# A change to a kernel

A Trainium2 kernel in Tile. Each change is traced through the code before it is run; then its result is given, and at the end why.

## The inputs

From the reference program:

~~~python
D_MODEL = 1024
BATCH = 1
SEQ = 512
DEPTH = 1
N_META = 16
D_FF = 2816
RET_HEADS = 4
RET_DK = 256
RET_DV = 512
RET_CHUNK = 128
ATT_HEADS = 8
ATT_DH = 128
IDX_HEADS = 8
IDX_DH = 64
TOPK_MAX = 256
DSA_QBLOCK = 32
ROPE_THETA = 10000.0
EPS = 1e-6
RET_QK = RET_HEADS * RET_DK
RET_V = RET_HEADS * RET_DV
ATT_W = ATT_HEADS * ATT_DH
IDX_Q = IDX_HEADS * IDX_DH
IN_SPLITS = (RET_QK, RET_QK, RET_V, RET_V, ATT_W, ATT_W, ATT_W, IDX_Q, IDX_DH, IDX_HEADS, D_MODEL, D_MODEL)
D_IN = sum(IN_SPLITS)
kernel_name = 'hybrid_retention_dsa_macaron'
_drawn_inputs = setup_inputs
def setup_inputs(seed: int = 0) -> dict:
    key = jax.random.key(seed)
    ks = jax.random.split(key, 16)
    f32 = jnp.float32
    def dense(k, fan_in, fan_out):
        return jax.random.normal(k, (DEPTH, fan_in, fan_out), f32) * fan_in ** -0.5
    def gain(k, shape):
        return 1.0 + 0.02 * jax.random.normal(k, shape, f32)
    return {
        'x': jax.random.normal(ks[0], (BATCH, SEQ, D_MODEL), f32),
        'meta_tokens': jax.random.normal(ks[1], (N_META, D_MODEL), f32),
        'ffn1_norm': gain(ks[2], (DEPTH, D_MODEL)),
        'ffn1_w_gate': dense(ks[3], D_MODEL, D_FF),
        'ffn1_w_up': dense(ks[4], D_MODEL, D_FF),
        'ffn1_w_down': dense(ks[5], D_FF, D_MODEL),
        'mix_norm': gain(ks[6], (DEPTH, D_MODEL)),
        'w_in': dense(ks[7], D_MODEL, D_IN),
        'w_ret_out': dense(ks[8], RET_V, D_MODEL),
        'w_att_out': dense(ks[9], ATT_W, D_MODEL),
        'w_mix_out': dense(ks[10], D_MODEL, D_MODEL),
        'ffn2_norm': gain(ks[11], (DEPTH, D_MODEL)),
        'ffn2_w_gate': dense(ks[12], D_MODEL, D_FF),
        'ffn2_w_up': dense(ks[13], D_MODEL, D_FF),
        'ffn2_w_down': dense(ks[14], D_FF, D_MODEL),
        'final_norm': gain(ks[15], (D_MODEL,)),
    }
def setup_inputs(seed=0):
    import zlib
    import numpy as np
    out = dict(_drawn_inputs(seed))
    spreads = {}
    factors = {'ffn1_norm': 5.001, 'mix_norm': 3.563, 'ffn2_norm': 7.467, 'final_norm': 2.86}
    for name, (base, spread) in spreads.items():
        noise = np.random.default_rng([zlib.crc32(name.encode()), seed]).standard_normal(out[name].shape)
        drawn = base * np.exp(spread * noise) if base else spread * noise
        out[name] = __import__('jax').numpy.asarray(drawn.astype(out[name].dtype))
    for name, factor in factors.items():
        out[name] = (out[name] * factor).astype(out[name].dtype)
    return out
~~~

## The kernel

This version passes the check below. Parts that the changes do not touch are left out, as marked.

~~~python
import math
from contextlib import ExitStack
import numpy as np
import concourse.bass as bass
import concourse.tile as tile
from concourse import mybir
from concourse.masks import make_identity
from concourse._compat import with_exitstack
F32 = mybir.dt.float32
F32R = mybir.dt.float32r
AF = mybir.ActivationFunctionType
ALU = mybir.AluOpType
PSUM = bass.MemoryType.PSUM
DRAM = bass.MemoryType.DRAM
P = 128
D = 1024
KD = D // P
S = 512
NM = 16
T = S + NM
# ... lines 21 to 28 left out
DV = 512
AH = 8
# ... lines 31 to 37 left out
OFF_RQ, OFF_RK, OFF_RV, OFF_RG = 0, 1024, 2048, 4096
# ... lines 39 to 68 left out
def kernel_body(ctx: ExitStack, tc: tile.TileContext, x, meta, g1, wg1, wu1, wd1, gm,
# ... lines 70 to 73 left out
    wg1, wu1, wd1, w_in = wg1[0], wu1[0], wd1[0], w_in[0]
# ... lines 75 to 77 left out
    def pool(name, bufs=1, space=None, side=None):
# ... lines 79 to 81 left out
        return tc.tile_pool(name=name, bufs=bufs, reuse_waits="tile", **kw)
    cpool = ctx.enter_context(tc.tile_pool(name="cpool", bufs=1))
    xpool = ctx.enter_context(tc.tile_pool(name="xpool", bufs=1))
    wpool = ctx.enter_context(tc.tile_pool(name="wpool", bufs=2))
    dpool = ctx.enter_context(tc.tile_pool(name="dpool", bufs=1, space=DRAM))
# ... lines 87 to 104 left out
        raw = wpool.tile([P, 2048], F32, tag="raw", name="raw", bufs=2)
# ... lines 106 to 133 left out
        def next(self):
            i = self.at
            self.at += 1
            j = i % self.step
            if j == 0:
                n = min(self.step, self.n - i) * P
                c = self.c0 + i * P
                self.raw = load_w(self.src[: self.nk * P, c : c + n], self.nk, n)
            return split_w(self.raw[:, :, j * P : (j + 1) * P])
    xs_now = {}
    def new_x(k, at=0):
# ... lines 145 to 150 left out
    REAL = slice(NM, T)
# ... lines 152 to 156 left out
    tp = {}
    def tmp():
        if tp.get("make"):
            return tp["make"]()
        return tp["pool"].tile([P, T], F32, tag="tmp", name="tmp", bufs=tp["bufs"])
# ... lines 162 to 200 left out
    R = cpool.tile([P, T], F32, name="R", tag="R", bufs=2)
    late = {}
    ssum2 = cpool.tile([P, T], F32, name="ssum2", tag="ssum2")
# ... lines 204 to 212 left out
    wx = dpool.tile([4, P, 8, S], F32, name="wx")
# ... lines 214 to 217 left out
    wrows1, wrows = (w[F0 * P : F1 * P, :].rearrange("(k two p) c -> two p k c", two=2, p=P) for w in (wd1, wd2))
    BLOCK_SUMS = ((1, 2, 1, ALU.add), (2, 0, 2, ALU.subtract), (0, 1, 0, ALU.subtract), (3, 3, 0, ALU.subtract))
    BLOCKS = ((0, C1), (1, C2), (0, C2), (1, C1))
# ... lines 221 to 233 left out
    def steps_through(steps, ahead=None):
# ... lines 235 to 268 left out
    class Sevens:
# ... lines 270 to 273 left out
        def wsum(self):
            return self.sums.tile([P, 4 * self.n], F32, tag="wsum", name="wsum", bufs=2)
# ... lines 276 to 389 left out
        def pair_steps(self, f, soon):
# ... lines 391 to 403 left out
            def take_up(i, ps, other):
# ... lines 405 to 407 left out
                tiles = u.rearrange("p (a b) t -> p a (b t)", a=2)
# ... lines 409 to 435 left out
    if True:
# ... lines 437 to 465 left out
        half = (slice(0, D // 2), slice(D // 2, D))
# ... lines 467 to 477 left out
        first_raw = [wpool.tile([P, 2048], F32, tag="raw", name="raw", bufs=2)[:, : KD * P]
                     .rearrange("p (k c) -> p k c", k=KD) for _ in range(2)]
        lo, hi = slice(0, 4), slice(4, 8)
        for cs, ks in zip(half, (lo, hi)):
# ... lines 482 to 491 left out
        def turned(h, ks):
# ... lines 493 to 528 left out
        tp.update(pool=st_pool, bufs=3)
        gap(fp, GAP1)
        sums = fp.tile([P, 5], F32, tag="sums", name="sums")
# ... lines 532 to 631 left out
        tp.update(pool=nrms.enter_context(pool("nrm", 1, side="right")), bufs=3)
        with tc.manual_schedule(engines=BUSY):
# ... lines 634 to 647 left out
            ts = s1.spare("h", "t")
# ... lines 649 to 666 left out
            ts = s1.spare("h", "t")
# ... lines 668 to 678 left out
        def down(f0, nf, taken_by, order=range(KD), load=load_w):
            raws = {}
            steps = []
            for c in order:
# ... lines 683 to 687 left out
                def run(w, lower, c=c):
                    ps = [s1.bank("psd")[:, :TH] for _ in range(2)]
                    mm3([(ps[0], one), (ps[1], two)], w, lambda k: s1.hid[f0 + k], nf)
                    lower()
                    s1.catch_up()
                    for p_, sl in zip(ps, (one, two)):
                        nc.vector.scalar_tensor_tensor(hT[c][:, sl], p_, 0.5, hT[c][:, sl], ALU.mult, ALU.add)
                    taken_by(c)
                    s1.next_sum4()
# ... lines 697 to 726 left out
        def one_row(tag):
            return cpool.tile([P, T], F32, tag=tag, name="hraw", bufs=2 if tag == "R" else 1)
        def spill1(f, u):
            k = (f - F0) // 2
            all4 = hidp.tile([P, 2, TX], F32, tag=turn(room_tags), name="ts")[:, :, :T].rearrange("p a (b t) -> p a b t", b=2)
            ts = [all4[:, i // 2, i % 2] for i in range(4)]
# ... lines 733 to 738 left out
        blocks = {}
# ... lines 740 to 750 left out
            t = hidp.tile([P, S], F32, tag="wq", name="wq")
# ... lines 752 to 779 left out
        def product1(tag, src, which, pool_of, taken, onto=None):
            steps, ws = [], []
            for j in range(4):
# ... lines 783 to 786 left out
                            wpool.tile([P, 2048], F32, tag="raw", name="raw", bufs=2)
# ... lines 788 to 801 left out
                def run(w, lower, j=j, d=d):
                    if j == 0 and onto is None:
                        streams[tag] = [unit[pool_of].tile([P, S], F32, tag="bank", name=f"ps{tag}")[:, :TH] for _ in range(4)]
                    if (tag, j) == ("Q", 0):
                        ahead[0] = 4
                    pss = streams[onto or tag]
                    h, l = (d["xp"][:, i] for i in range(2))
                    first, last = j == 0 and onto is None, j == 3
                    parts = [finish(*i) for i in FINISHED.get((tag, j), ())]
                    begun = 2 - len(parts)
                    for c in range(4):
                        for k in range(2):
                            for i, (a, m) in enumerate(((w[0], h), (w[0], l), (w[1], h))):
                                nc.tensor.matmul(pss[c], a[:, k, c * P : (c + 1) * P], m[:, k, :],
                                                 start=first and k == 0 and i == 0, stop=last and k == 1 and i == 2,
                                                 skip_group_check=onto is not None)
                        if c == 0:
                            lower()
                        if last:
                            taken(c, pss[c])
                        if c == 1:
                            s1.catch_up()
                        if 0 <= c - begun < len(parts):
                            parts[c - begun][0]()
                        if 0 <= c - 2 - begun < len(parts):
                            parts[c - 2 - begun][1]()
# ... lines 828 to 835 left out
        def begin_sums(c):
            if c == 0:
                late["R"] = cpool.tile([P, T], F32, name="R2", tag="R", bufs=2)
# ... lines 839 to 848 left out
        steps = down(0, 4, keep_sums)
# ... lines 850 to 897 left out
                nc.vector.scalar_tensor_tensor(hT[k], hT[k], gains[:, 1, k : k + 1], late["R"], ALU.mult, ALU.mult)
        bq = {(r, c): hT4[r - 1][:, :, (first, second)[c - 1]] for r in (1, 2) for c in (1, 2)}
        ts = {}
# ... lines 901 to 911 left out
        def early_step(i):
# ... lines 913 to 917 left out
            def run(w, lower):
                if i == 0:
                    enter_mixer()
                if i > 6:
                    outs, ps = halves(mm_tile("psrk"))
                elif i == 4:
                    ps = mm_tile("psik")[:, :S]
                    outs = [(ps, sl)]
                else:
                    ps = sm_tile("psiq" if i < 4 else "psrq")[:, : sl.stop - sl.start]
                    outs = [(ps, sl)]
                mm3(outs, w, xs, KD)
                early_ps[i] = ps
                lower()
                beside[i]()
# ... lines 933 to 971 left out
        def bring():
            for i, (at, width, n) in enumerate(((ret_k, 576, T), (ret_q, S, S))):
                t = hall(i, "rqk")
                at.extend(tuple(t[:, (2 * j + i) * width :][:, :n] for j in range(2)) for i in range(2))
            for i in range(2):
                nc.sync.dma_start(ret_k[i][0].bitcast(F32), fk[i])
                nc.sync.dma_start(ret_q[i][0].bitcast(F32), fs[:, 1 + i, :])
                tables.append(out_tile())
                nc.sync.dma_start(tables[i], rope[2, i])
# ... lines 981 to 1001 left out
        class Values:
# ... lines 1003 to 1012 left out
            def sums(self, n, j):
# ... lines 1014 to 1029 left out
            def leave(self, i, half, r):
                nc.gpsimd.dma_start(vst[2 * self.u + i, :, :, 2 * half : 2 * half + 2, :].rearrange("p c b d -> p c (b d)"),
# ... lines 1032 to 1036 left out
            def last_tokens(self):
                ps = sm_tile("psvl")
                for i, qs in enumerate((("11", "12"), ("21", "22"))):
# ... lines 1040 to 1052 left out
            def steps(self, nxt, beside):
# ... lines 1054 to 1056 left out
                def step(i):
                    n, name, bank_ = self.PRODUCTS[i // 2]
                    j, onto = i % 2 * 2, i // 2 in (2, 4, 5, 6)
                    def pre():
                        if i in early_sums:
                            self.sums(*early_sums[i])
                    def run(w, lower):
                        if i in (0, 6):
                            t_ = mm_tile(f"psv{bank_}")
                            d[bank_] = [t_[:, :S], t_[:, S:]]
                            d[bank_ + "w"] = t_
                        if i == 2:
                            d["Z"] = [sm_tile("psvZ") for _ in range(2)]
                        for t in range(2):
                            for k in range(2):
                                xh, xl = self.tokens(name, j + k, t)
                                for m, (a, b) in enumerate(((xh, w[0]), (xl, w[0]), (xh, w[1]))):
                                    nc.tensor.matmul(d[bank_][t], a, b[:, k, :], start=not onto and j + k + m == 0,
                                                     stop=j + k == 3 and m == 2, skip_group_check=onto)
                            if t == 0:
                                lower()
                        if i == 2:
                            self.last_tokens()
                        if i in (1, 5, 7):
                            d[i] = room("part")
                            nc.scalar.activation(self.by_columns(d[i]), self.by_tokens(d[bank_ + "w"]), AF.Copy)
                        if i == 3:
                            for t in range(2):
                                r = self.by_columns(d[1])[:, t]
                                nc.vector.tensor_tensor(r, d["Z"][t].rearrange("p (c d) -> p c d", c=4), r, ALU.add)
                            self.leave(0, 0, d[1])
                        if i == 9:
                            self.take("X", d[7])
                            self.leave(1, 1, d[7])
                        if i == 11:
                            self.take("Y", d[5])
                            self.leave(0, 1, d[5])
                        if i == 13:
                            r = room("part")
                            nc.scalar.activation(self.by_columns(r), self.by_tokens(d["Xw"]), AF.Copy)
                            self.leave(1, 0, r)
                        if i in beside:
                            beside[i]()
                        if nxt and i in after:
                            nxt.load(after[i])
                    return (pre, lambda: q[n][:, j : j + 2], run, XO)
                return [step(i) for i in range(14)]
        def gate_step(c0, i):
            raw = {}
            def pre():
                raw[0] = load_w(w_in[:, c0 : c0 + P], KD, P)
            def run(w, lower):
                ps = sm_tile("psgate")
                mm3([(ps, REAL)], w, xs, KD)
                lower()
                t = room("gate")[:, :S]
                nc.scalar.activation(t, ps, AF.Sigmoid)
                nc.gpsimd.dma_start(gd[i], t)
            return (pre, lambda: raw[0], run, 0)
# ... lines 1116 to 1121 left out
        blocks["now"] = bring_two(0) + bring_first(0)
        pool_order(wx1[3, :, 0, :], wrows1[1][:, 0, C1])
        pipe = steps_through(steps, ahead)
        with tc.manual_schedule(engines=BUSY):
# ... lines 1126 to 1151 left out
            s1.add_t(4, s1.quarter(2, 1), s1.ts[2])
            for _ in range(3):
# ... lines 1154 to 1156 left out
            for _ in range(n_busy - 8):
# ... lines 1158 to 1166 left out
            for _ in range(n_dense - n_busy - 4):
# ... lines 1168 to 1175 left out
    def rope_swap(ps, cos, sin, half, n, eng=nc.gpsimd):
        a, b = tmp(), tmp()
        av, bv = a[:, :n], b[:, :n]
        for r in range(0, P, 2 * half):
            lo, hi = slice(r, r + half), slice(r + half, r + 2 * half)
# ... lines 1181 to 1186 left out
    def index_steps():
# ... lines 1188 to 1192 left out
        for j in (3, 2, 1):
            n = P * (j + 1)
            for h0 in range(0, IH, 2):
                qh, ql = iqh[:, h0 // 2, :], iql[:, h0 // 2, :]
                qs = slice((j - 1) * P, j * P)
                pair = [sm_tile("pssc") for _ in range(2)]
                for i, (a, b) in enumerate(((qh, ikh), (qh, ikl), (ql, ikh))):
                    for ps, r in zip(pair, (0, 64)):
                        nc.tensor.matmul(ps[:, :n], a[r : r + 64, qs], b[r : r + 64, :n], start=i == 0, stop=i == 2)
                rels = [tmp() for _ in pair]
                for rel, ps in zip(rels, pair):
                    nc.scalar.activation(rel[:, :n], ps[:, :n], AF.Relu)
                for h, rel in enumerate(rels, h0):
                    nc.vector.scalar_tensor_tensor(
                        score[j], rel[:, :n], wt[:, j, h : h + 1],
                        caus[:, S - n :] if h == 0 else score[j], ALU.mult, ALU.add)
                yield
    def select_steps():
        for j in range(4):
            nc.gpsimd.memset(bias[j][:, :NM], 0.0)
        nc.gpsimd.tensor_copy(bias[0][:, NM:], caus[:, S - P :])
        for j in (3, 2, 1):
            for _ in range(TOPK // 8):
                top = bp.tile([P, 8], F32, tag="top", name="top", bufs=2)
                nc.vector.max(top, score[j])
                nc.vector.match_replace(score[j], top, score[j], MARK)
                yield
# ... lines 1220 to 1225 left out
    def tails(p, n):
        tp.update(v=stacked(p, "vtail", S), p=stacked(p, "ptail", n))
    def split_values(i, parts):
# ... lines 1229 to 1233 left out
        return [(parts[0][:, c, :], parts[1][:, c, :], tp["v"][:TR, c * P : (c + 1) * P]) for c in range(4)]
    def place_tails(i):
        for r, part in ((0, 0), (32, 0), (64, 1)):
            nc.gpsimd.dma_start(tp["v"][r : r + NM].bitcast(F32).rearrange("q (c d) -> q c d", c=4),
                                vd[i, part].rearrange("(c q) d -> q c d", q=32)[:NM])
    def split_rows(src, t, order):
        nc.scalar.activation(t[:NM], src, AF.Copy)
        at = [32 * i for i in range(1, 3) if order[i] == "h"][0]
# ... lines 1242 to 1247 stand in the diff
    def tanh_half(t, ps):
        nc.scalar.activation(t, ps, AF.Tanh, scale=0.5)
    def gate(cols, gp):
# ... lines 1251 to 1267 left out
    if True:
        TT = nc.vector.tensor_tensor
        heads = [dict(t=[], sg=[], o=[]) for _ in range(RH)]
        def bring_index():
# ... lines 1272 to 1282 left out
            for i, t in enumerate((cosi, sini)):
# ... lines 1284 to 1289 left out
            nc.sync.dma_start(caus, causal)
            for i, t in enumerate((cos, sin)):
# ... lines 1292 to 1313 left out
        def values_in(h):
# ... lines 1315 to 1319 left out
            heads[h]["vs"] = [(parts[0][:, c, :], parts[1][:, c, :], tp["v"][:TR, c * P : (c + 1) * P]) for c in range(4)]
            for low in lows:
                low()
        def rope_pieces(pa, pb, cs, sn, n, at):
# ... lines 1324 to 1328 left out
            yield
            b = new(pb, sn)
            yield
            TT(a, a, b, ALU.subtract)
            low = in_two(a, *at[0])
            yield
            a = new(pb, cs)
            yield
            b = new(pa, sn)
            yield
# ... lines 1339 to 1341 left out
            yield
            low()
            yield
        def some(steps_, n):
            for _ in range(n):
                next(steps_)
        def decayed(h):
# ... lines 1349 to 1351 left out
            for kb in range(5):
                kn = P if kb < 4 else NM
                n = S - KQ[kb]
                ps = sm_tile("psst")
                ks = slice(kb * P, kb * P + kn)
                for k in range(2):
                    for i, (a, b) in enumerate(((rk[k][0], rq[k][0]), (rk[k][0], rq[k][1]), (rk[k][1], rq[k][0]))):
                        nc.tensor.matmul(ps[:kn, :n], a[:, ks], b[:, KQ[kb] :],
                                         start=k == 0 and i == 0, stop=k == 1 and i == 2)
                t = tmp()
                u0 = UB + NM + KQ[kb] - kb * P
                TT(t[:kn, :n], ps[:kn, :n], u[:kn, u0 : u0 + n], ALU.mult)
                low()
                if kb < 4:
                    ph = rt.tile([P, wide(n)], F32R, tag=f"ph{kb}", name="ph")[:, :n]
                    pl = rt.tile([P, wide(n)], F32R, tag=f"pl{kb}", name="pl")[:, :n]
                    low = in_two(t[:, :n], ph, pl)
                    prob.append((ph, pl))
                else:
                    split_rows(t[:NM, :NM], tp["p"][:, :NM], "hlh")
            heads[h]["prob"] = prob
        def weighted(ps, vb, prob):
            for kb in range(4):
                vh, vl = (part[:, kb * P : (kb + 1) * P] for part in vb[:2])
                ph, pl = prob[kb]
                for i, (a, b) in enumerate(((vh, ph), (vh, pl), (vl, ph))):
                    nc.tensor.matmul(ps[:, KQ[kb] :], a, b, start=kb == 0 and i == 0, stop=False)
            nc.tensor.matmul(ps[:, KQ[4] :], vb[2], tp["p"][:TR, :NM], start=False, stop=True)
        def weigh(h, c):
# ... lines 1381 to 1386 left out
            if c % 2 == 0:
                d["to"] = rt.tile([P, 2, S], F32, tag="to", name="to", bufs=2)
            t = d["to"][:, c % 2, :]
# ... lines 1390 to 1399 left out
        def norm_sums(h):
# ... lines 1401 to 1405 left out
            nc.vector.tensor_scalar(ms[:, :4], col[:, :4], 1.0 / DV, EPS, ALU.mult, ALU.add)
            r = d["rcol"] = rt.tile([P, 5], F32, tag="rcol", name="rcol", bufs=2)
            nc.gpsimd.tensor_tensor(r[:, :4], ms[:, :4], mhalf[:, :4], ALU.pow)
        def norm_diag(h):
            d = heads[h]
            diag = tmp()[:, :S]
            d["diag"] = hi, lo = [tmp()[:, :S].bitcast(F32R) for _ in range(2)]
# ... lines 1413 to 1415 left out
        def norm_all(h):
            d = heads[h]
            ps = sm_tile("psn")
            for i, part in enumerate(d["diag"]):
# ... lines 1420 to 1435 left out
        def tiles(key, src, c0, n, nk=KD, width=P):
            def one(i):
                def pre():
                    if i % 2 == 0:
                        m = min(2, n - i) * width
                        raws[key, i] = load_w(src[: nk * P, c0 + i * width : c0 + i * width + m], nk, m)
                return pre, lambda: raws[key, i // 2 * 2][:, :, i % 2 * width : (i % 2 + 1) * width]
            return [one(i) for i in range(n)]
        picks = {}
        def pick(n):
            for _ in range(n):
# ... lines 1447 to 1449 left out
        def proj(name, sl, between, behind):
            def run(w, lower):
                if sl is None:
                    outs, ps = halves(mm_tile(name))
                else:
                    ps = sm_tile(name)
                    outs = [(ps, sl)]
                mm3(outs, w, xs, KD, between=between)
                lower()
                behind(ps)
            return run
        def steps_of(tiles_, runs, *how):
            return [(*t, r, 0, *how) for t, r in zip(tiles_, runs)]
        THREE = ((2, pair), (4, pair), (7, pair))
        def gates_of(h):
# ... lines 1465 to 1484 left out
            def behind_3(ps):
# ... lines 1486 to 1490 left out
                    picks["steps"] = select_steps()
                elif h == 1:
                    for _ in picks["pairs"]:
                        pass
# ... lines 1495 to 1498 left out
            sums, spread = (6, lambda: norm_sums(p)), (4, lambda: norm_all(p))
            inside = [()] * 4
            if h == 1:
                parts = [(2, lambda c=c: two_normed_parts(p, c)) for c in (0, 2)]
                inside = [((1, pair), (4, pair), sums), ((1, pair), spread, (6, pair)),
                          ((1, pair), parts[0], (4, pair), (6, pair)), ((1, pair), parts[1], (4, pair), (6, pair))]
            elif h:
                some_picks = (3, lambda: pick(1))
                inside = [(sums,), (spread,), (some_picks,), (some_picks,)]
            runs = [proj("psrg", REAL, i, b) for i, b in zip(inside, (behind_0, behind_1, behind_2, behind_3))]
            if h == 0:
                run0 = runs[0]
                def first(w, lower):
                    bring_index()
                    run0(w, lower)
                runs[0] = first
            return steps_of(tiles(("rg", h), w_in, OFF_RG + h * DV, 4), runs)
        def queries_keys(h):
            pss, p = {}, h - 1
            ropes = heads[h]["ropes"] = {}
            def q0(ps):
                pss["qa"] = ps
                if h == 1:
# ... lines 1522 to 1544 left out
            return (steps_of(tiles(("rq", h), w_in, OFF_RQ + h * DK, 2), [proj("psrq", REAL, (), q0), proj("psrq", REAL, (), q1)])
                    + steps_of(tiles(("rk", h), w_in, OFF_RK + h * DK, 2), [proj("psrk", None, (), k0), proj("psrk", None, inside, k1)]))
        def outputs(h, beside):
            def step(i):
                def run(w, lower):
                    if h == 0 and i == 0:
                        ixs.close()
                        ap = accs.enter_context(pool("acc", 1, side="right"))
                        acc_r.extend(ap.tile([P, S], F32, tag=f"accr{c}", name=f"accr{c}") for c in range(KD))
                        vr["pool"] = vrs.enter_context(pool("vraw", 1, side="right"))
                    if i == 0:
                        if h + 1 < RH:
                            new_decay(h + 1)
                            place_tails(h + 1)
                        if h + 1 < RH:
                            heads[h + 1]["raw"] = fetch_values(h + 1, vraw())
                    pss = [sm_tile("psro") for _ in range(2)]
                    rounds = [(j, 0, 4) for j in range(2)] if i else [(j, k, k + 2) for k in (0, 2) for j in range(2)]
                    for n, (j, k0, k1) in enumerate(rounds):
                        ps = pss[j]
                        mm3([(ps, slice(0, S))], [t[:, k0:k1, j * P : (j + 1) * P] for t in w],
                            lambda k: heads[h]["o"][k0 + k], k1 - k0, k0 == 0, True, k0 > 0)
                        if n == 0:
                            lower()
                            beside(i)
                        if k1 < 4:
                            continue
                        a = acc_r[2 * i + j]
                        if h == 0:
                            nc.scalar.activation(a, ps, AF.Copy)
                        else:
                            TT(a, ps, a, ALU.add)
                    if i == 3 and h + 1 < RH:
                        decayed(h + 1)
                        if h + 2 == RH:
                            attention_tables()
                        values_in(h + 1)
                return run
            how = ("dma",) if h + 1 == RH else ()
            return steps_of(tiles(("ro", h), w_ro[h * DV : (h + 1) * DV, :], 0, 4, DV // P, 2 * P),
                            [step(i) for i in range(4)], *how)
# ... lines 1586 to 1592 left out
        def attention_tables():
            for j, later in enumerate(("", "later ")):
# ... lines 1595 to 1597 left out
            for i, t in enumerate(("cos", "sin")):
# ... lines 1599 to 1616 left out
        def last_2(ps):
            first_kq.append(ps)
            low = norm_diag(p)
            pick(1)
# ... lines 1621 to 1626 stand in the diff
            n = 4 - (h == p)
            more += queries_keys(h) + gates[:n] + outputs(h - 1, beside_outputs(h - 1)) + gates[n:]
        more += steps_of(tiles("gr", w_in, OFF_GR + 2 * P, 2), [proj("psgate", REAL, (), last_0), proj("psgate", REAL, (), last_1)])
        more += steps_of(tiles("ak", w_in, OFF_AK, 1), [proj("psak", None, ((3, lambda: norm_sums(p)),), last_2)])
        more += steps_of(tiles("aq", w_in, OFF_AQ, 1), [proj("psaq", REAL, ((1, lambda: norm_all(p)), (2, lambda: two_normed_parts(p, 0)),
                                                                                  (3, lambda: two_normed_parts(p, 2))), last_3)])
        def beside_last(i):
# ... lines 1634 to 1638 left out
            if i == 2:
                for c, t in enumerate(last_gates, 2):
# ... lines 1641 to 1643 left out
        more += steps_of(tiles("gr4", w_in, OFF_GR + 4 * P, 1), [proj("psgate", REAL, (), first_kq.append)], "dma")
# ... lines 1645 to 1658 left out
        def attention_steps(kind, what, tiles_):
            def step(i, t):
                return (t[0], lambda: in_parts(t[1]()), lambda w, lower: at_step[kind](*what, i, w, lower), 0)
            return [step(i, t) for i, t in enumerate(tiles_)]
        def gate_for(kind, h):
            c = gates_left.pop(0)
            return attention_steps(kind, (h, *c), tiles(c, w_in, {"ga": OFF_GA, "gr": OFF_GR}[c[0]] + c[1] * P, 1))
        more = attention_steps("first", (), tiles(("gr", 5), w_in, OFF_GR + 5 * P, 1))
        for h in range(AH):
            if h + 1 < AH:
                for kind, c0 in (("query", OFF_AQ), ("key", OFF_AK)):
                    more += attention_steps(kind, (h,), tiles((kind, h), w_in, c0 + (h + 1) * P, 1))
                if h == 0:
                    more += gate_for("gate", h)
            else:
# ... lines 1674 to 1679 stand in the diff
        with tc.manual_schedule(engines=BUSY):
            for _ in range(4):
                next(pipe)
        dense.close()
        later.close()
        tp["make"] = None
        sel = ExitStack()
        bp = sel.enter_context(pool("bp", 1, side="right"))
        bias = [bp.tile([P, NM + P * (j + 1)], F32, tag=f"bias{j}", name=f"bias{j}") for j in range(4)]
        score = [None] + [bp.tile([P, P * (j + 1)], F32, tag=f"score{j}", name=f"score{j}") for j in range(1, 4)]
        caus = bp.tile([P, S], F32, tag="caus", name="caus")
        gap(bp, 8)
# ... lines 1692 to 1702 left out
        wt = bp.tile([P, 4, IH], F32, tag="wt", name="wt")
        rts = ExitStack()
        rt = rts.enter_context(pool("rt"))
        tp.update(pool=rt, bufs=4)
        gap(rt, 16)
        tails(rt, 64)
        ixs_at = [rt.tile([P, 2, S], F32, tag="to", name="ixs", bufs=2).rearrange("p a t -> p (a t)") for _ in range(2)]
# ... lines 1710 to 1712 left out
        ia, ib = ixs_at[0::2], ixs_at[1::2]
        ka, kb_ = tmp(), tmp()
        with tc.manual_schedule(engines=BUSY):
            while "begun" not in at_step:
                next(pipe)
            for _ in picks["steps"]:
                pass
        first_gate, = first_kq
# ... lines 1721 to 1743 stand in the diff
    with pool("ao") as ao:
# ... lines 1745 to 1751 stand in the diff
            scale = DH**-0.5
            TT, act = nc.vector.tensor_tensor, nc.scalar.activation
            kq, ad, pending = {"k": att["k"], "q": att["q"]}, {}, []
# ... lines 1755 to 1758 left out
            def rope_parts(ps, cs, sn, n):
                a, b = tmp()[:, :n], tmp()[:, :n]
                TT(a, ps, cs, ALU.mult)
                yield
                act(b[64:], ps[:64], AF.Copy)
                act(b[:64], ps[64:], AF.Copy)
                yield
                TT(b, b, sn, ALU.mult)
                TT(a, a, b, ALU.add)
                yield a
            def scores(q, k):
                done = []
                m = at.tile([P, 4, 4], F32, tag="stat", name="stat", bufs=2)
                for j in (2, 1, 0, 3):
# ... lines 1773 to 1780 left out
                    for i, (a, b) in enumerate(((q[0], k[0]), (q[0], k[1]), (q[1], k[0]))):
# ... lines 1782 to 1795 left out
            def turned(j, n, s, m):
                if "z" not in ad:
                    z = ad["z"] = hall(0, "turned", F32)[:, : 17 * P].rearrange("p (b j q) -> p b j q", j=4, q=32)
                    for i in range(3):
                        nc.gpsimd.memset(z[:, 4 * i + 5 : 16, i, :], 0.0)
                z = ad["z"]
# ... lines 1802 to 1806 left out
            def trip(h):
                z, d = ad["z"], pt[h % 2]
# ... lines 1809 to 1811 left out
                last = at.tile([NM, NM], F32, tag="last", name="last", bufs=2)
                nc.gpsimd.dma_start(last, z[P - NM :, 16, 3, NM:])
                ad["next"] = (d, last)
            def fetch(h):
# ... lines 1816 to 1823 stand in the diff
            def come_back(kbs):
                raws_, last = ad["trip"]
                lows = []
                for kb in kbs:
                    raw = raws_[kb]
                    j0 = max(kb - 1, 0)
                    v = raw.rearrange("p (a j q) -> p j a q", a=4, j=4)[:, j0:]
                    w = S - j0 * P
                    off = -(KQ[kb] - j0 * P) % 64
                    both = []
                    for c in "hl":
                        t = at.tile([P, wide(off + w)], F32R, tag=f"pt{c}{kb}", name=f"pt{c}")[:, off : off + w]
                        both.append(t.rearrange("p (j a q) -> p j a q", a=4, q=32))
                    lows.append(in_two(v, *both))
                    ad["parts"][kb] = [t.rearrange("p j a q -> p (j a q)")[:, KQ[kb] - j0 * P :] for t in both]
                if 3 in kbs:
                    t = tp["p"][:, :NM]
                    for at_ in (0, 64):
                        act(t[at_ : at_ + NM], last, AF.Copy)
                    lows.append(lambda: TT(t[32 : 32 + NM], last, t[:NM].bitcast(F32), ALU.subtract))
                return lows
            def weigh_v(h):
# ... lines 1846 to 1855 stand in the diff
                pending.clear()
# ... lines 1857 to 1864 stand in the diff
                    normed(*one_)
                lower()
                for one_ in done:
                    turned(*one_)
# ... lines 1869 to 1885 left out
            def values_raw(i):
                src = vst[i].rearrange("p c b d -> p c (b d)")
                parts = ad["values"] = [v[:, 4 * i - 16 : 4 * i - 12, :] for v in vo]
                nc.gpsimd.dma_start(parts[0], src)
            def values_parts(i):
                src, parts = vst[i].rearrange("p c b d -> p c (b d)"), ad["values"]
# ... lines 1892 to 1894 left out
                vs.extend((parts[0][:, c, :], parts[1][:, c, :], tp["v"][:TR, c * P : (c + 1) * P]) for c in range(4))
# ... lines 1896 to 1903 left out
            def query_step(h, i, w, lower):
                def query():
                    ps = ad["q"] = sm_tile("psaq")
                    mm3([(ps, REAL)], w, xs, KD)
                half_scores(h, lower, query)
            def key_step(h, i, w, lower):
                parts, ps = halves(mm_tile("psak"))
                ad["k"] = ps
                mm3(parts, w, xs, KD)
                rope_ = rope_parts(ad["q"], cos[:, REAL], sin[:, REAL], S)
# ... lines 1914 to 1929 left out
            def gate_step_(h, kind, c, i, w, lower):
                catch_up()
                ad["taken"] = gate_product(kind, c, w, lambda: sm_tile("psga"))
# ... lines 1933 to 1939 left out
            def weighed_gate(h, kind, c, i, w, lower):
                taken = gate_product(kind, c, w, lambda: sm_tile("psga"))
                if "taken" in ad:
                    ad.pop("taken")()
# ... lines 1944 to 1956 stand in the diff
                    taken()
                    lower()
                    low()
                    ad["later"] = [lower]
                else:
                    catch_up()
                    lower()
# ... lines 1964 to 1973 stand in the diff
                    values_parts(5)
                if h == 4:
                    place_tails(5)
            def out_step(i, w, lower):
# ... lines 1978 to 1985 left out
            at_step.update({"first": first_step, "query": query_step, "key": key_step, "gate": gate_step_,
                            "scored gate": scored_gate, "weighed gate": weighed_gate, "out": out_step})
            vs = []
            place_tails(4)
            with tc.manual_schedule(engines=BUSY):
# ... lines 1991 to 1997 stand in the diff
        mg = []
        with pool("ou") as ou:
            tp.update(pool=ou, bufs=3)
            for c in range(2):
# ... lines 2002 to 2005 left out
            for c in range(KD):
# ... lines 2007 to 2021 left out
                if c in doubled:
                    nc.scalar.activation(mh, t, AF.Copy, scale=0.5)
                    nc.vector.scalar_tensor_tensor(ml, t, 0.5, mh.bitcast(F32), ALU.mult, ALU.subtract)
# ... lines 2025 to 2035 stand in the diff
    hTok = [hpool.tile([P, D], F32, tag=f"hTok{b}", name=f"hTok{b}") for b in range(4)]
    ssum3 = hpool.tile([P, S], F32, tag="ssum3", name="ssum3")
    R3 = hpool.tile([P, S], F32, tag="R3", name="R3")
    s2 = Sevens(S, S, wg2, wu2)
    s2.sums = ctx.enter_context(pool("sums2", 1))
    with pool("om") as ou:
        tp.update(pool=ou, bufs=3)
# ... lines 2043 to 2071 left out
        ps0 = [sm_tile("psg") for _ in range(2)]
# ... lines 2073 to 2080 left out
        for _ in norm:
            pass
# ... lines 2083 to 2085 left out
    R = R3
    mixps.close()
    with pool("hid2") as hidp, ExitStack() as later:
# ... lines 2089 to 2096 left out
        ts, pr = s2.spare("h", "t"), s2.spare("l", "pr")
        with tc.manual_schedule(engines=BUSY):
            psus = [tile_of(w, "psu")]
            w = split_w(raw0[:, :, P:])
            st = [s2.gate_of(ps0[i], ts[:, i, :], R) for i in range(2)]
# ... lines 2102 to 2105 left out
            s2.normed(0, R)
# ... lines 2107 to 2111 left out
            s2.normed(1, R)
# ... lines 2113 to 2116 left out
            ts = s2.spare("h", "t")
            st = [s2.gate_of(pss[0], ts[:, 0, :], R)]
            s2.add_t(2, s2.quarter(2, 2), s2.ts[1])
# ... lines 2120 to 2124 left out
            st.append(s2.gate_of(pss[1], ts[:, 1, :], R))
# ... lines 2126 to 2128 left out
        def products(ps, b, k, w, j, first, last, onto=False):
            h, l = s2.hid[k]
            bs = slice(b * P, (b + 1) * P)
            for i, (a, m) in enumerate(((h, w[0]), (h, w[1]), (l, w[0]))):
                nc.tensor.matmul(ps, a[:, bs], m[:, j, :], start=first and i == 0, stop=last and i == 2,
                                 skip_group_check=onto)
        def down(f0, nf, n, taken_by):
            d = {}
            steps = []
            for at in range(n):
# ... lines 2139 to 2141 left out
                        d["raw"] = wpool.tile([P, 2048], F32, tag="raw", name="raw", bufs=2).rearrange("p (k c) -> p k c", k=4)
# ... lines 2143 to 2145 left out
                def run(w, lower, c=c, k0=k0):
                    if k0 == 0:
                        d["ps"] = [s2.bank("psd") for _ in range(4)]
                    for b in range(4):
                        for k in range(k0, k0 + 2):
                            products(d["ps"][b], b, f0 + k, w, k - k0, k == 0, k == nf - 1)
                        if b == 1:
                            lower()
                            s2.catch_up()
                    if k0 == nf - 2:
                        for b in range(4):
                            add_sums(b, slice(c * S, (c + 1) * S), d["ps"][b])
                            taken_by(b, c)
                    s2.next_sum4()
                steps.append((pre, lambda at=at: d[at], run))
            return steps, d
        def keep(b, c):
            pass
        fin = {}
        def square_sum(b, i, cs):
            junk = fin["p"].tile([P, 512], F32, tag="junk", name="junk", bufs=2)
            nc.scalar.activation(junk[:, : cs.stop - cs.start], hTok[b][:, cs], AF.Square,
                                 accum_out=fin["sums"][:, b, i : i + 1])
        def mean(b, i, last):
            at = fin["sums"][:, b, i : i + 1]
            nc.vector.tensor_scalar(at, at, 1.0 / D, fin["sums"][:, b, i - 1 : i] if i else EPS, ALU.mult, ALU.add)
# ... lines 2172 to 2175 left out
        def mean_square(b, i, cs):
            h, at = hTok[b][:, cs], fin["sums"]
# ... lines 2178 to 2180 left out
        def root(b, i):
            r = fin["p"].tile([P, 1], F32, tag="fr", name="fr", bufs=4)
            nc.gpsimd.tensor_tensor(r, fin["sums"][:, b, i : i + 1], mhalf[:, 0:1], ALU.pow)
# ... lines 2184 to 2187 left out
        def finish(b, i, cs, last=False):
# ... lines 2189 to 2201 left out
        def spill(f, u):
            k = (f - F0) // 2
            ts = hidp.tile([P, 2, S], F32, tag=turn(room_tags), name="ts").rearrange("p a (b t) -> p (a b) t", b=2)
            for i, (a, b) in enumerate(((u[:, 1], u[:, 0]), (u[:, 3], ts[:, 0]), (u[:, 3], u[:, 1]), (u[:, 2], ts[:, 1]))):
                nc.gpsimd.tensor_tensor(ts[:, i], a, b, ALU.subtract)
            for i, t in enumerate((u, ts)):
                nc.gpsimd.dma_start(hx[4 * i : 4 * i + 4, :, k, :].rearrange("o p t -> p o t"), t)
        s2.spill = {f: (lambda u, f=f: spill(f, u)) for f in range(F0, F1, 2)}
        def part_raw():
            i = turn(raw_tags)
            if i == 0:
                return cpool.tile([P, T], F32, tag="R", name="hraw", bufs=2)[:, :S]
            if i == 1:
                return cpool.tile([P, T], F32, tag="ssum2", name="hraw")[:, :S]
            return hpool.tile([P, S], F32, tag="ssum3", name="hraw")
        streams, ahead, behind = {}, [4], []
        def product(tag, src, which, taken, onto=None):
            steps, ws = [], []
            for j in range(4):
# ... lines 2221 to 2225 left out
                            wpool.tile([P, 2048], F32, tag="raw", name="raw", bufs=2)
# ... lines 2227 to 2239 left out
                def run(w, lower, j=j, d=d):
                    if j == 0 and onto is None:
                        streams[tag] = [s2.bank(f"ps{tag}") for _ in range(2)]
                    pss = streams[onto or tag]
                    for b in range(2):
                        half_product(pss[b], d, w, b, j == 0 and onto is None, j == 3 or (tag, b, j) == ("Q", 1, 1),
                                     onto is not None)
                        if b == 0:
                            lower()
                            s2.catch_up()
                            if behind:
                                behind.pop(0)()
                    if j == 3:
                        taken(pss)
                steps.append((pre, upper, run, d))
            return steps
        def half_product(ps, d, w, b, first, last, onto, cs=slice(0, S)):
# ... lines 2257 to 2267 left out
        def finished(half, i, cs, last=False):
# ... lines 2269 to 2283 left out
        steps = down(0, 4, 4, keep)[0]
# ... lines 2285 to 2298 left out
        with tc.manual_schedule(engines=BUSY):
# ... lines 2300 to 2330 left out
            fin["sums"] = fp.tile([P, 4, 4], F32, tag="sums", name="sums")
# ... lines 2332 to 2388 left out
~~~

## The check

Each version is built for the chip and then run in the instruction-level simulator with its race detector on. The run must end, and the outputs must be finite and agree with the reference within bounds. A version can fail by a data race, a semaphore race, a deadlock, NaN or inf, wrong values, a read of memory that it has not written, or a refusal by the build. The simulator fills memory that was never written with NaN and refuses most reads of bytes that still belong to an earlier tile. Tile gives a tile its slot at its first write; tiles of one tag take their slots in the order in which the code first writes them, while other ready work may be reordered; a deadlock over slots is found when the kernel is built. The race detector takes semaphore waits and drains, with what follows from them, as order. Queue order serves between TensorE's matmuls and transposes, except in the row-tile case below; on another engine it does not order a compute instruction's write after an earlier compute instruction's read, whatever the distance. It also counts as data races, when nothing orders them, two engines on one PSUM bank and 32-partition quadrant, reads included; two matmuls from different row tiles of one tiling mode into one bank and quadrant; and two Pool instructions in which different Q7 cores both read or both write the same 16 partitions, the cores being counted from each operand's start partition. A wait on an engine's compute instruction covers its earlier compute instructions. Most reads of SBUF or PSUM bytes last written under another tensor's name are refused, padding included.

## Change 1, to the kernel above

~~~diff
--- before.py
+++ after.py
@@ -1242,6 +1242,23 @@
         nc.scalar.activation(t[at : at + NM], src, AF.Copy)
         at = 32 * order.index("l")
         nc.vector.tensor_tensor(t[at : at + NM], src, t[:NM].bitcast(F32), ALU.subtract)
+    def block_room(tag):
+        if tag == "R":
+            return cpool.tile([P, T], F32, tag="R", name="wq", bufs=2)[:, :S]
+        if tag == "ssum2":
+            return cpool.tile([P, T], F32, tag="ssum2", name="wq")[:, :S]
+        return bp.tile([P, S], F32, tag=tag, name="wq")
+    def block_sums(n):
+        for k in range(n):
+            ts = []
+            for tag, (half, cs) in zip(("R", "R", "ssum2", "caus"), BLOCKS):
+                ts.append(block_room(tag))
+                tc.keep_in_program_order(nc.sync.dma_start(ts[-1], wrows[half][:, k, cs]))
+            yield
+            for i, (to, x, y, op) in enumerate(BLOCK_SUMS):
+                nc.vector.tensor_tensor(ts[to], ts[x], ts[y], op)
+                tc.keep_in_program_order(nc.sync.dma_start(wx[i, :, k, :], ts[to]))
+                yield
     accs, vrs = ExitStack(), ExitStack()
     acc_r = []
     vr = {}
@@ -1621,6 +1638,12 @@
             low()
         def last_3(ps):
             first_rope(ps, REAL, S, att["q"])()
+        block_steps = block_sums(8)
+        def with_block(step):
+            def run(w, lower):
+                step[2](w, lower)
+                next(block_steps, None)
+            return (*step[:2], run, *step[3:])
         more = gates_of(0)
         for h in range(1, RH):
             gates = gates_of(h)
@@ -1674,6 +1697,7 @@
                 more += gate_for("scored gate", h)
             more += gate_for("weighed gate", h)
         more += attention_steps("out", (), tiles("ao", w_ao, 0, 2))
+        steps[-36:] = [with_block(step) for step in steps[-36:]]
         last_step = steps[-1]
         steps[-1] = (*last_step[:2], lambda w, lower: (last_step[2](w, lower), at_step.update(begun=True)), *last_step[3:])
         steps += more
@@ -1721,23 +1745,6 @@
         rts.close()
     vrs.close()
     ao_cols, psats = Cols(w_ao, 0, KD), []
-    def block_room(tag):
-        if tag == "R":
-            return cpool.tile([P, T], F32, tag="R", name="wq", bufs=2)[:, :S]
-        if tag == "ssum2":
-            return cpool.tile([P, T], F32, tag="ssum2", name="wq")[:, :S]
-        return bp.tile([P, S], F32, tag=tag, name="wq")
-    def bring_blocks(k):
-        ts = []
-        for tag, (half, cs) in zip(("R", "R", "ssum2", "score3"), BLOCKS):
-            ts.append(block_room(tag))
-            tc.keep_in_program_order(nc.sync.dma_start(ts[-1], wrows[half][:, k, cs]))
-        return ts
-    def block_sums(k, *ts):
-        for i, (to, x, y, op) in enumerate(BLOCK_SUMS):
-            tc.keep_in_program_order(nc.vector.tensor_tensor(ts[to], ts[x], ts[y], op))
-            nc.sync.dma_start(wx[i, :, k, :], ts[to])
-            yield
     def out_tile_ends(w, ps):
         mm3([(ps, slice(0, S))], [part[:, KD - 1 :] for part in w], lambda k: ao_parts[KD - 1], 1, False, True, True)
         return ps
@@ -1745,7 +1752,7 @@
         vo = [ao.tile([P, AH, S], F32R, tag=f"vo{i}", name="vo") for i in range(2)]
         ao_parts = [(vo[0][:, c, :], vo[1][:, c, :]) for c in range(AH)]
         with pool("at") as at:
-            tp.update(pool=at, bufs=6)
+            tp.update(pool=at, bufs=7)
             cos, sin = att["cos"], att["sin"]
             gap(at, 32)
             tails(at, 48)
@@ -1816,8 +1823,8 @@
                 d, last = ad["next"]
                 raws_ = []
                 for kb in range(4):
-                    raw = at.tile([P, S], F32, tag="turned", name="turned", bufs=3) if kb < 3 else \
-                        bp.tile([P, S], F32, tag="caus", name="turned")
+                    raw = at.tile([P, S], F32, tag="turned", name="turned", bufs=2) if kb < 2 else \
+                        bp.tile([P, S], F32, tag=("score3", "caus")[kb - 2], name="turned")
                     nc.sync.dma_start(raw, d[kb].rearrange("b k q -> (b k) q"))
                     raws_.append(raw)
                 ad["trip"], ad["parts"] = (raws_, last), [None] * 4
@@ -1846,10 +1853,6 @@
                 ps = mm_tile("psao")[:, :S]
                 weighted(ps, vs[h], ad["parts"])
                 return lambda: in_two(ps, *ao_parts[h])
-            def sums_end(h):
-                for _ in ad["sums"]:
-                    pass
-                ad["blocks"] = bring_blocks(h - 1)
             def half_scores(h, lower, beside):
                 done = scores(kq["q"], kq["k"])
                 catch = list(pending)
@@ -1857,8 +1860,6 @@
                 beside()
                 for do in ad.pop("later", ()):
                     do()
-                if h > 2:
-                    sums_end(h - 1)
                 m = done[0][3]
                 nc.vector.reciprocal(m[:, 3], m[:, 2])
                 for one_ in done:
@@ -1944,13 +1945,10 @@
                 if h > 0:
                     out_ = weigh_v(h - 1)
                     pending.insert(0, lambda: out_()())
-                sums = ad["sums"] = block_sums(h - 2, *ad["blocks"]) if h > 1 else iter(())
                 if h + 1 < AH:
                     rope_ = rope_parts(ad["k"], cos, sin, T)
                     next(rope_)
                     next(rope_)
-                    next(sums, None)
-                    next(sums, None)
                     y = next(rope_)
                     kq["k"] = att["later k"]
                     low = in_two(y, *kq["k"])
@@ -1964,10 +1962,6 @@
                     lower()
                     pending.insert(0, taken)
                 fetch(h)
-                if h == 1:
-                    ad["blocks"] = bring_blocks(0)
-                if h + 1 == AH:
-                    sums_end(h)
                 if h == 1:
                     values_raw(5)
                 if h == 2:
@@ -1991,7 +1985,6 @@
                 for _ in pipe:
                     pass
                 weigh_v(AH - 1)()()
-            blocks = ad["blocks"]
             ao_cols.next_at(2)
         mgs = ExitStack()
         mgp = mgs.enter_context(pool("mgp", 1, side="right"))
@@ -2025,11 +2018,6 @@
                 else:
                     split(t, mh, ml)
                 mg.append((mh, ml))
-                if c in (1, 4):
-                    for _ in block_sums(6 + c // 4, *blocks):
-                        pass
-                    if c == 1:
-                        blocks = bring_blocks(7)
     rtabs.close()
     f1s.close()
     hpool = ctx.enter_context(pool("hpool", 1))
~~~

### Trace

1. The hunks, in order.
 - `block_room`/`block_sums(n)` move up. They use tags "R" (two slots), "ssum2" and, as fourth, "caus" of `bp` instead of "score3". Loads and stores on `nc.sync` go through `keep_in_program_order`; the vector sums no longer do.
 - `block_steps = block_sums(8)` and `with_block`, which calls `next(block_steps, None)` after a step's run.
 - `steps[-36:]` is wrapped, before `begun` is attached and before `steps += more`.
 - The old `block_room`, `bring_blocks`, `block_sums(k, *ts)` go.
 - `tp.update(pool=at, bufs=7)`: one more [P, 528] F32 tmp.
 - `fetch`: "turned" has 2 slots, and blocks 2 and 3 use "score3" and "caus" in `bp`.
 - `sums_end`, its calls, `ad["sums"]`, `ad["blocks"]`, two `next(sums, None)` and `blocks = ad["blocks"]` go.
 - The loop over c in the "ou" part loses the sums for 6 and 7.

2. First, the arithmetic of one block. `BLOCKS` gives ts[0] = (0, C1), ts[1] = (1, C2), ts[2] = (0, C2), ts[3] = (1, C1). The four operations are ts1 = ts2 + ts1, ts2 = ts0 - ts2, ts0 = ts1 - ts0, ts3 = ts3 - ts0. `wx[i]` receives ts1, ts2, ts0, ts3 for i = 0 to 3. The table and the store line are the same as the removed text, so each finished block holds the same values. The third operation overwrites ts0 after the second has read it, both on Vector, and Tile tracks these dependences. In this part the values are right.

3. The slots of a block. For k = 0 the tiles are R slot a, R slot b, ssum2, caus. For k = 1 the same four slots are asked for again, and each load must wait until the block's stores have read the old tile: `nc.sync.dma_start(wx[i, :, k, :], ts[to])` comes before the next trip's loads in program order on the same queue. The store waits on the vector sum, which waits on loads issued earlier on that queue. No cycle arises from these four lines.

4. Is the tag "caus" free when the first block takes it? The causal table is written by `nc.sync.dma_start(caus, causal)` in the first gate step and read by `index_steps` (h == 0 pair of each j) and by `nc.gpsimd.tensor_copy(bias[0][:, NM:], caus[:, S - P :])` at the first `next` of `select_steps`. The printed list of steps is gates_of(0) 0–3, queries_keys(1) 4–7, gates(1) 8–11, outputs(0) 12–15, then 12 for h = 2 (16–27). For h = 3, if `p` there is 3, come 4, 3, 4 and 1 (28–39), then gr 40–41, ak 42, aq 43. The last outputs and gr4 stand partly in omitted lines; with four outputs and one gr4 the list ends at 48. Then `steps[-36:]` begins at 13, after `for _ in picks["pairs"]` in gates(1) has been drained. Whether `select_steps` has made its first `next` by then hangs on omitted lines (`pick`, `beside_outputs`). If it had not, a read of `caus` would stand after the new tile's write, and the slot would deadlock if Tile could not move that read ahead. This stays open, without weight.

5. The number of turns given to the generator. Each k makes one yield after the four loads and one after each of four sums: 5 yields. `block_sums(8)` needs 40 calls to reach its 40th yield, and the store for (k = 7, i = 3) is issued within that 40th call. Who calls it? Only `next(block_steps, None)` in `with_block`, once per wrapped step, and `steps[-36:]` wraps 36 steps. The wrapping of `last_step` adds no further call.
 - Call 1: loads of k = 0. Calls 2–5: sums i = 0 to 3 of k = 0.
 - Call 6: loads of k = 1. Calls 7–10: its sums.
 - Call 16: loads of k = 3; calls 17–20: its sums.
 - Call 31: loads of k = 6; calls 32–35: its sums and stores.
 - Call 36: loads of k = 7, then yield.
 There is no call 37 to 40.

6. Could something drain the rest? `block_steps` is a new name, so unchanged omitted lines cannot use it, and the diff shows every added line. The loops `for _ in pipe` and `for _ in picks["steps"]` run other generators, and an already wrapped step runs once. The removed `sums_end`, which ran the old generators dry, and the removed `for _ in block_sums(6 + c // 4, *blocks)` have no successor. So `wx[0:4, :, 7, :]` is never written, while the four loads for k = 7 are made and never used.

7. Is k = 7 needed? `wx` is `dpool.tile([4, P, 8, S])`, and the earlier version wrote k = 0–5 for h = 2 to 7, then 6 at c = 1 and 7 at c = 4. In the second feed-forward, `product` runs `for j in range(4)` with two weight blocks per trip, which is 8 blocks, so j = 3 covers k = 6 and 7. The load lines themselves are omitted, but the weights of these products are what `wx` was made for; the first feed-forward has its own `wx1`. The bytes at k = 7 are 4 × 128 × 512 floats of a DRAM tile with no other printed writer. The simulator fills them with NaN, so the load of j = 3 meets never-written memory before any sum is taken.

8. Remaining places. The pool `at` gains one tmp of 2112 bytes and loses one "turned" of 2048 bytes, 64 bytes net before padding; the total cannot be formed. `fetch` takes "score3" in `bp`, whose score is last used by `select_steps`, drained by `for _ in picks["steps"]` before the attention part. "caus" there waits for the k = 7 block tile, whose only access is its load, so it is released. The Vector operands of the block sums all lie in SBUF at partition 0, so for them the start-quadrant hazard the Trainium skill describes on its VectorE page does not arise.

9. Weighing. The short count, 36 calls against 40, is certain on every schedule and leaves a quarter of `wx`'s last pair unwritten. A slot deadlock over "caus" is only possible and rests on unseen lines. The forecast is a read of unwritten DRAM in the second feed-forward; the same bytes would otherwise surface as NaN.

Verdict before the run: it reads memory that it has not written, or goes out of bounds (chance of passing: 4 in 100).

### Result

The version produced NaN or inf.

~~~text
NonfiniteError: wx_92 has 65536 nan elements, 50%
~~~

## Trying a fix

Steps 5 to 7 found this: wx_92's 65536 NaN elements are one 128 × 512 block, 50% of a two-block read. Block k = 7 lacks calls 37 to 40. Draining block_steps after the selection supplies them without starting earlier on "caus", as a longer wrapped slice would.

~~~diff
--- before.py
+++ after.py
@@ -1742,4 +1742,6 @@
             for _ in picks["steps"]:
                 pass
+            for _ in block_steps:
+                pass
         first_gate, = first_kq
         rts.close()
~~~

The drain makes the four missing sums and stores of k = 7, so all eight blocks of wx are written before the second feed-forward. It takes no new tile and stands before fetch asks for "caus", so its waits point only to earlier work. The failing run named no deadlock and reached a read of wx, which weighs for the printed slots. A second fault after that read, in the remaining products, is possible but unlikely. Chance of passing: 88 in 100.

The patched version passed the check.

The pass confirms that block 7 was what was missing, and that "caus" and the new drain fit in the build; it was not run on a chip. The patch cures the fault and adds no order between engines beyond what the four added sums and stores need. It gives up spreading the last four sums over wrapped steps. Fewer yields in `block_sums` would be another place to mend. That the run reached a two-block read of `wx` rests on left-out load lines.

## Why change 1 failed

The rule that decides the case comes from the check: in the simulator, DRAM that was never written holds NaN. With it goes one of Python: a generator executes only as far as it is called or drained. Before the change, block 7 was written by `block_sums(6 + c // 4, *blocks)` at c = 4, which ran its generator dry.

A chip would likely be harmed too: if the left-out loads read `wx` as step 7 has it, the second feed-forward would take whatever DRAM held as weight sums (not run).

The trace in hindsight. The forecast was right in cause: steps 5 and 6 decided it. The report is NaN in a read of `wx`, not a refused read, though step 9 foresaw NaN. One false statement is in step 9: "leaves a quarter of `wx`'s last pair unwritten". Block 7 is half of the pair k = 6, 7 and an eighth of `wx`. Step 4 rested on left-out lines for the index of the first wrapped step and for `picks`; its slot deadlock over "caus" is settled, since the failing version built and ran, and the patched version keeps that tag and passed. Step 7 took the reader from left-out load lines; the count of NaN elements fits it.

To carry over. When work moves into a generator advanced once per step, count its yields up to the last store against the number of wrapped steps, and look for a drain where old drains were removed.
